# Two-layer modulated backbone: feed-forward, windowed attention, convolution and pooling

A Trainium2 kernel in Tile, and a series of changes to it. Each change is traced through the code, then its result is given.

The kernel keeps the activations transposed in `X`, eight chunks of 128 features by 640 tokens, and runs two layers of feed-forward, mixer and feed-forward, each with a modulation scale, shift and gate. The products made by `product` and `half_product` take weights and activations split into a high and a low F32R part and accumulate three products per chunk in PSUM on the tensor engine. ScalarE makes the high parts and activation functions, VectorE the low parts, normalisation and residuals, and GpSimd some elementwise work. The row factor `R` is computed only when `scaled` first asks for it, and the first three feed-forward products, `head`, are made before that and stay in their banks. Tagged pools give each tile a slot at its first write, and the framework's dependencies and semaphores order all engines and DMAs.

## The inputs

The reference program's inputs, by name, type and shape:

~~~text
x_prompt: float32 [1, 128, 1024]
x_sample: float32 [1, 512, 1024]
cache_k: float32 [1, 2, 128, 2, 64]
cache_v: float32 [1, 2, 128, 2, 64]
c: float32 [1, 1024]
c_ctx: float32 [1024]
mod_w: float32 [2, 1024, 9216]
mod_b: float32 [2, 9216]
norm_g: float32 [2, 3, 1024]
ffn1_wi: float32 [2, 1024, 5632]
ffn1_wo: float32 [2, 2816, 1024]
ffn2_wi: float32 [2, 1024, 5632]
ffn2_wo: float32 [2, 2816, 1024]
w_in: float32 [2, 1024, 1536]
w_out: float32 [2, 1024, 1024]
pool_w: float32 [2, 4, 64, 64]
pool_scale: float32 [2, 256]
conv_dw: float32 [2, 31, 256]
conv_b: float32 [2, 256]
conv_norm_g: float32 [2, 256]
conv_pw: float32 [2, 256, 256]
q_norm_g: float32 [2, 64]
k_norm_g: float32 [2, 64]
sink: float32 [2, 8]
~~~

## The kernel

This version passes the check below.

~~~python
from contextlib import ExitStack
import numpy as np
import concourse.bass as bass
import concourse.tile as tile
from concourse import mybir
from concourse._compat import with_exitstack
F32 = mybir.dt.float32
F32R = mybir.dt.float32r
I32 = mybir.dt.int32
AF = mybir.ActivationFunctionType
ALU = mybir.AluOpType
PSUM = bass.MemoryType.PSUM
P = 128
D = 1024
KD = D // P
NLAT = 512
NCTX = 128
T = NLAT + NCTX
HALF = T // 2
DEPTH = 2
DFF = 2816
NH = DFF // P
EPS = 1e-6
TAPS = 31
GRID_W = 64
SEG = ((0, NLAT, 0), (NLAT, T, 1))
GROUPS = ((0, 6), (6, 12), (12, 18), (18, 22))
CPAD = TAPS // 2
CLEN = CPAD + NLAT + CPAD + NCTX + CPAD
COUT = NLAT + CPAD + NCTX
PPAD = 8
PLEN = PPAD + NLAT + PPAD + NCTX + PPAD
TMP = 688
FILL = (1,) * 20
FILL_MODS = ((5, 7, 6, 8), (1,), (5, 7, 6, 8))
BANKS = {"a": 3, "s": 2, "t": 1, "o": 1, "x": 1}
POOL_TAPS = 30
CONV_AT = 14
TAP_PLAN = ((1,) * 10 + (2,) * 10, (3,) * 10 + (0,) * 10)
ORDER, BEHIND = ("kv", "q0", "cg", "ca"), ("q1", "pl")
EARLY = {}
PLAN = (0, 1, 0, 1, 0, 1, 0, 1, 0, 1, 0, 1, 0, 1, 0, 1, 0, 1, 0, 1)
WINDOWS = ((0, 3, 3), (0, 4, 1), (1, 4, 1), (2, 3, 0))
LTILE = (0, 1, 3, 4)
C_COS, C_SIN, C_MASK, C_EDGE, C_ID, C_SEL, C_W = 0, 512, 1024, 1792, 1872, 2000, 2002
C_N = 2004
def shape_constants():
    c = np.zeros((P, C_N), np.float32)
    t = np.arange(NLAT)
    inv = (10000.0 ** (-np.arange(0, 32, 2, dtype=np.float32) / np.float32(32))).astype(np.float32)
    for p in range(P):
        d = p % 64
        pos = (t // GRID_W if d < 32 else t % GRID_W).astype(np.float32)
        ang = pos * inv[d % 16]
        c[p, C_COS:C_COS + NLAT] = np.cos(ang)
        c[p, C_SIN:C_SIN + NLAT] = np.sin(ang) * (-1.0 if d % 32 < 16 else 1.0)
    q = np.arange(P)[:, None]
    k = np.arange(P)[None, :]
    c[:, C_MASK + 128:C_MASK + 256] = np.where(k >= q, 0.0, -1e30)
    c[:, C_MASK + 512:C_MASK + 640] = np.where(k <= q, 0.0, -1e30)
    for p in range(P):
        for ch in range(2):
            w = (2, 4, 8, 16)[2 * ch + p // 64]
            e = np.ones(40)
            for i in range(8):
                e[i] = w / (min(i + w // 2, 128) - max(i - w // 2, 0))
                n, tt = 128, 120 + i
                e[8 + i] = w / (min(tt + w // 2, n) - (tt - w // 2))
            e[24:32] = e[0:8]
            e[32:40] = e[8:16]
            c[p, C_EDGE + 40 * ch:C_EDGE + 40 * ch + 40] = e
            c[p, C_W + ch] = 1.0 / w
    c[:, C_ID:C_ID + P] = np.eye(P)
    c[:64, C_SEL] = 1.0
    c[64:, C_SEL + 1] = 1.0
    return c
@with_exitstack
def backbone(ctx: ExitStack, tc: tile.TileContext, ins, consts, y_prompt, y_sample, out_k, out_v):
    nc = tc.nc
    V, A, G, PE = nc.vector, nc.scalar, nc.gpsimd, nc.tensor
    one = ctx.enter_context(tc.tile_pool(name="one", bufs=1))
    wpool = ctx.enter_context(tc.tile_pool(name="w", bufs=2))
    work = ctx.enter_context(tc.tile_pool(name="work", bufs=2))
    psum = ctx.enter_context(tc.tile_pool(name="psum", bufs=2, space=PSUM))
    pair_no = [0]
    recent = {}
    use = {"pairs": ("aa", "ss", "at")}
    def bank(name, tag="o"):
        return psum.tile([P, 512], F32, tag=tag, name=name, bufs=BANKS[tag])
    def bank_pair(name):
        tags = use["pairs"][pair_no[0] % len(use["pairs"])]
        pair_no[0] += 1
        return bank(name + "_a", tags[0]), bank(name + "_b", tags[1])
    def tmp(name, n=T, dt=F32):
        return work.tile([P, n], dt, tag="tmp", name=name, padded_shape=[P, TMP], bufs=7)
    def half(name, n=512):
        return work.tile([P, n], F32, tag="S", name=name, padded_shape=[P, 512], bufs=7)
    def act(shape, dt, name):
        return work.tile(shape, dt, tag="act", name=name, padded_shape=[P, 2, T] if len(shape) == 3 else [P, 2 * T], bufs=9)
    def small(name, n):
        return work.tile([P, n], F32, tag="small", name=name, padded_shape=[P, 16], bufs=24)
    X = one.tile([P, KD, T], F32, name="X")
    con = one.tile([P, C_N], F32, name="con")
    nc.scalar.dma_start(out=con[:, C_ID:C_N], in_=consts[:, C_ID:C_N])
    ident = con[:, C_ID:C_ID + P]
    sel = con[:, C_SEL:C_SEL + 2]
    ones = one.tile([P, P], F32, name="ones")
    V.memset(ones, 1.0)
    def transposed(rows, name, srcs, queue):
        t = tmp(name + "_r", P)
        for r0, src in srcs:
            n = src.shape[0]
            queue.dma_start(out=t[r0:r0 + n, 0:src.shape[1]], in_=src)
        ps = bank(name + "_ps")
        PE.transpose(ps[:, :rows], t[:rows, :], ident[:rows, :rows])
        o = one.tile([P, rows], F32, name=name)
        V.tensor_copy(o, ps[:, :rows])
        return o
    cT = transposed(16, "cT", [
        (0, ins["c"].rearrange("b (k p) -> (b k) p", p=P)),
        (8, ins["c_ctx"].rearrange("(k p) -> k p", p=P)),
    ], nc.sync)
    C = one.tile([P, KD, 32], F32, name="C")
    V.memset(C, 0.0)
    for i in range(2):
        A.activation(out=C[:, :, i], in_=cT[:, 8 * i:8 * i + 8], func=AF.Silu)
    def bias_of(l, queue):
        return transposed(72, f"mod_b{l}", [(0, ins["mod_b"][l].rearrange("(r p) -> r p", p=P))], queue)
    mod_b = [bias_of(0, nc.scalar)]
    vec = transposed(60, "vec", [
        (0, ins["norm_g"].rearrange("l j (k p) -> (l j k) p", p=P)),
        (48, ins["pool_scale"].rearrange("l (k p) -> (l k) p", p=P)),
        (52, ins["conv_b"].rearrange("l (k p) -> (l k) p", p=P)),
        (56, ins["conv_norm_g"].rearrange("l (k p) -> (l k) p", p=P)),
    ], nc.scalar)
    par = {}
    def late_parameters():
        nc.gpsimd.dma_start(out=con[:, 0:C_ID], in_=consts[:, 0:C_ID])
        mod_b.append(bias_of(1, nc.gpsimd))
        par["taps"] = transposed(DEPTH * TAPS * 2, "taps", [(0, ins["conv_dw"].rearrange("l t (k p) -> (l t k) p", p=P))], nc.gpsimd)
        qkg = one.tile([P, 4], F32, name="qkg")
        for i, nm in enumerate(("q_norm_g", "k_norm_g")):
            for h in range(2):
                nc.gpsimd.dma_start(out=qkg[64 * h:64 * h + 64, 2 * i:2 * i + 2], in_=ins[nm].rearrange("l d -> d l"))
        sink = one.tile([P, 16], F32, name="sink")
        nc.gpsimd.dma_start(out=sink, in_=ins["sink"].rearrange("l h -> (l h)").partition_broadcast(P))
        nsink = one.tile([P, 16], F32, name="nsink")
        V.tensor_scalar(out=nsink, in0=sink, scalar1=-1.0, scalar2=None, op0=ALU.mult)
        par.update(qkg=qkg, sink=sink, nsink=nsink)
    def load_x(i):
        xt = act([P, D], F32, f"xt{i}")
        nc.sync.dma_start(out=xt, in_=ins["x_sample"][0, i * P:(i + 1) * P, :] if i < 4 else ins["x_prompt"][0])
        return xt
    def place_x(i, xt):
        for q in range(2):
            ps = bank(f"xT{i}{q}", "ast"[(2 * i + q) % 3])
            for kk in range(4):
                k = 4 * q + kk
                PE.transpose(ps[:, kk * P:(kk + 1) * P], xt[:, k * P:(k + 1) * P], ident)
            V.tensor_copy(out=X[:, 4 * q:4 * q + 4, i * P:(i + 1) * P], in_=ps.rearrange("p (k t) -> p k t", k=4))
    for i in range(3):
        place_x(i, load_x(i))
    modv = [one.tile([P, 9, KD, 2], F32, name=f"modv{l}") for l in range(DEPTH)]
    def modulation(l, v):
        st = {}
        def step(t):
            if t == 0:
                st["ps"] = bank(f"mod_{l}_{v}", "x")
            ps = st["ps"]
            raw = wpool.tile([P, 2, D], F32, tag="raw", name=f"mw_{l}_{v}_{t}", bufs=3)
            nc.sync.dma_start(
                out=raw,
                in_=ins["mod_w"][l, 2 * t * P:(2 * t + 2) * P, v * D:(v + 1) * D].rearrange("(k p) f -> p k f", p=P),
            )
            for kk in range(2):
                k = 2 * t + kk
                w = raw[:, kk, :].rearrange("p (j g c) -> p j g c", g=4, c=32)
                for g in range(4):
                    PE.matmul(ps[32 * g:32 * g + 32, 0:256], C[:, k, :], w[:, :, g, :], start=(k == 0), stop=(k == KD - 1))
            if t < 3:
                return
            mt = half(f"modT_{l}_{v}", 256)
            V.transpose(out=mt, in_=ps[:, 0:256])
            b = mod_b[l][:, v * KD:(v + 1) * KD].unsqueeze(2).to_broadcast([P, KD, 2])
            V.tensor_tensor(out=modv[l][:, v], in0=mt.rearrange("p (j c) -> p j c", c=32)[:, :, 0:2], in1=b, op=ALU.add)
        return [lambda t=t: step(t) for t in range(4)]
    def mod_steps(l, vs):
        return [f for v in vs for f in modulation(l, v)]
    def asmall(name):
        return work.tile([P, 2], F32, tag="asmall", name=name, bufs=16)
    def scale_of(l, j):
        a = small(f"a_{l}_{j}", 16)
        o = (l * 3 + j) * KD
        g = vec[:, o:o + KD].unsqueeze(2).to_broadcast([P, KD, 2])
        av = a.rearrange("p (k c) -> p k c", c=2)
        V.scalar_tensor_tensor(out=av, in0=modv[l][:, 3 * j + 1], scalar=1.0, in1=g, op0=ALU.add, op1=ALU.mult)
        return av
    def rsqrt(v, n, name):
        y = small(name + "_y", n)
        V.tensor_scalar(out=y.bitcast(I32), in0=v.bitcast(I32), scalar1=-0.5, scalar2=1597463007.0, op0=ALU.mult, op1=ALU.add)
        for i in range(3):
            w = small(f"{name}_w{i}", n)
            V.tensor_tensor(out=w, in0=y, in1=y, op=ALU.mult)
            V.scalar_tensor_tensor(out=w, in0=w, scalar=-0.5, in1=v, op0=ALU.mult, op1=ALU.mult)
            y2 = small(f"{name}_y{i}", n)
            V.scalar_tensor_tensor(out=y2, in0=w, scalar=1.5, in1=y, op0=ALU.add, op1=ALU.mult)
            y = y2
        return y
    def rstd_diag(acc, n, name):
        ps = bank(name + "_ss")
        for i in range(5):
            PE.matmul(ps[:, i:i + 1], acc[:, i * P:(i + 1) * P], ones[:, 0:1], start=True, stop=True)
        v = small(name + "_v", 5)
        V.tensor_scalar(out=v, in0=ps[:, 0:5], scalar1=1.0 / n, scalar2=EPS, op0=ALU.mult, op1=ALU.add)
        y = rsqrt(v, 5, name)
        dg = tmp(name + "_dg")
        dv = dg.rearrange("p (i c) -> p i c", c=P)
        V.tensor_tensor(out=dv, in0=ident.unsqueeze(1).to_broadcast([P, 5, P]), in1=y.unsqueeze(2).to_broadcast([P, 5, P]), op=ALU.mult)
        return dg
    def rstd_spread(dg, name, R, tags=None):
        if R is None:
            R = work.tile([P, T], F32, tag="R", name=name, bufs=1)
        pbs = [bank(f"{name}_{t}", t) for t in tags] if tags else bank_pair(name)
        for s in range(2):
            pb = pbs[s]
            PE.matmul(pb[:, :HALF], ones, dg[:, s * HALF:(s + 1) * HALF], start=True, stop=True)
            A.activation(out=R[:, s * HALF:(s + 1) * HALF], in_=pb[:, :HALF], func=AF.Copy)
        return R
    def rstd_later(acc, n, name, tags=None):
        R = []
        def get():
            if not R:
                R.append(rstd_spread(rstd_diag(acc, n, name), name, None, tags))
            return R[0]
        return get
    def raw_tile(src, nk, name):
        raw = wpool.tile([P, nk, 256], F32, tag="raw", name=name, padded_shape=[P, KD, 256], bufs=3)
        nc.sync.dma_start(out=raw, in_=src.rearrange("(k p) f -> p k f", p=P))
        return raw
    def w_pair(nk, name):
        return [wpool.tile([P, nk, P], F32R, tag=t, name=f"{name}_{t}", padded_shape=[P, KD, P]) for t in ("wh", "wl")]
    def split_w(raw, nk, c, name, tiles=None):
        wh, wl = tiles or w_pair(nk, name)
        src = raw[:, :, c * P:(c + 1) * P]
        recent["act"] = A.activation(out=wh, in_=src, func=AF.Copy)
        V.tensor_tensor(out=wl, in0=src, in1=wh.bitcast(F32), op=ALU.subtract)
        return wh, wl
    def half_product(w, moving, nk, ps, lo, n):
        wh, wl = w
        for k in range(nk):
            h, l = moving(k)
            for i, (ww, xx) in enumerate(((wh, h), (wh, l), (wl, h))):
                PE.matmul(ps[:, :n], ww[:, k, :], xx[:, lo:lo + n], start=(k == 0 and i == 0), stop=(k == nk - 1 and i == 2))
    def product(w, moving, nk, extra, name, order=None):
        wh, wl = w
        pa, pb = bank_pair(name)
        nb = HALF + extra
        order = order or range(nk)
        for k in order:
            h, l = moving(k)
            for i, (ww, xx) in enumerate(((wh, h), (wh, l), (wl, h))):
                for ps, lo, n in ((pa, 0, HALF), (pb, HALF, nb)):
                    PE.matmul(ps[:, :n], ww[:, k, :], xx[:, lo:lo + n], start=(k == order[0] and i == 0), stop=(k == order[-1] and i == 2))
        return pa, pb
    def new_xa(name):
        return (work.tile([P, KD, T + 2], F32R, tag="xa", name=name + "_h"), work.tile([P, KD, T + 2], F32R, tag="xa", name=name + "_l"))
    def shift_cols(xa, l, j):
        h, lo = xa
        sh = modv[l][:, 3 * j]
        A.activation(out=h[:, :, T:T + 2], in_=sh, func=AF.Copy)
        V.tensor_tensor(out=lo[:, :, T:T + 2], in0=sh, in1=h[:, :, T:T + 2].bitcast(F32), op=ALU.subtract)
    def xa_chunk(xa, a, k, seg=SEG):
        h, lo = xa
        for s, e, c in seg:
            A.activation(out=h[:, k, s:e], in_=X[:, k, s:e], func=AF.Copy, scale=a[:, k, c:c + 1])
        for s, e, c in seg:
            V.scalar_tensor_tensor(out=lo[:, k, s:e], in0=X[:, k, s:e], scalar=a[:, k, c:c + 1], in1=h[:, k, s:e].bitcast(F32), op0=ALU.mult, op1=ALU.subtract)
    def sq_chunk(acc, k, name):
        if k == 0:
            A.activation(out=acc, in_=X[:, 0, :], func=AF.Square)
        else:
            s = tmp(name)
            A.activation(out=s, in_=X[:, k, :], func=AF.Square)
            G.tensor_tensor(out=acc, in0=acc, in1=s, op=ALU.add)
    def xa_moving(xa):
        return lambda k: (xa[0][:, k, :], xa[1][:, k, :])
    def scaled(pa, pb, R, name):
        R = R()
        t = tmp(name + "_t")
        b = small(name + "_b", 2)
        V.tensor_copy(b, pb[:, HALF:HALF + 2])
        V.tensor_tensor(out=t[:, :HALF], in0=pa[:, :HALF], in1=R[:, :HALF], op=ALU.mult)
        recent["dve"] = V.tensor_tensor(out=t[:, HALF:], in0=pb[:, :HALF], in1=R[:, HALF:], op=ALU.mult)
        return t, b
    def residual(pa, pb, m, gate):
        for ps, o, s, e, c in ((pa, 0, 0, HALF, 0), (pb, HALF, HALF, NLAT, 0), (pb, HALF, NLAT, T, 1)):
            V.scalar_tensor_tensor(out=X[:, m, s:e], in0=ps[:, s - o:e - o], scalar=gate[:, m, c:c + 1], in1=X[:, m, s:e], op0=ALU.mult, op1=ALU.add)
    def gate_of(l, j, f):
        g = small(f"gate_{l}_{j}", 16)
        gv = g.rearrange("p (k c) -> p k c", c=2)
        V.tensor_scalar(out=gv, in0=modv[l][:, 3 * j + 2], scalar1=f, scalar2=None, op0=ALU.mult)
        return gv
    def ffn(l, j, xa, R, wi, wo, gate, after, fill, head=None):
        hid = {}
        def more():
            if fill:
                fill.pop(0)()
        def pair(p):
            sg = []
            for part in range(2):
                if head and p == 0:
                    raw = raws[part]
                else:
                    raw = raw_tile(wi[:, part * DFF + p * 256:part * DFF + (p + 1) * 256], KD, f"wi{l}{j}_{p}_{part}")
                more()
                for c in range(2):
                    nm = f"f{l}{j}_{p}_{part}{c}"
                    pa, pb = head.pop(0) if head else product(split_w(raw, KD, c, nm), xa_moving(xa), KD, 2, nm)
                    t, b = scaled(pa, pb, R, nm)
                    if part == 0:
                        s = work.tile([P, T], F32, tag="sg", name=nm + "_s", padded_shape=[P, TMP], bufs=3)
                        for s0, e0, cc in SEG:
                            A.activation(out=s[:, s0:e0], in_=t[:, s0:e0], func=AF.Silu, bias=b[:, cc:cc + 1])
                        sg.append(s)
                    else:
                        for s0, e0, cc in SEG:
                            V.scalar_tensor_tensor(out=t[:, s0:e0], in0=t[:, s0:e0], scalar=b[:, cc:cc + 1], in1=sg[c][:, s0:e0], op0=ALU.add, op1=ALU.mult)
                        h = act([P, 2, T], F32R, nm + "_h")
                        A.activation(out=h[:, 0, :], in_=t, func=AF.Copy)
                        V.tensor_tensor(out=h[:, 1, :], in0=t, in1=h[:, 0, :].bitcast(F32), op=ALU.subtract)
                        hid[2 * p + c] = h
        def out_group(gi):
            lo, hi = GROUPS[gi]
            for mp in range(4):
                raw = raw_tile(wo[lo * P:hi * P, mp * 256:(mp + 1) * 256], hi - lo, f"wo{l}{j}_{gi}_{mp}")
                more()
                for c in range(2):
                    m = 2 * mp + c
                    nm = f"o{l}{j}_{gi}_{m}"
                    w = split_w(raw, hi - lo, c, nm)
                    pa, pb = product(w, lambda k: (hid[lo + k][:, 0, :], hid[lo + k][:, 1, :]), hi - lo, 0, nm)
                    residual(pa, pb, m, gate() if callable(gate) else gate)
                    if gi == len(GROUPS) - 1:
                        after(m)
        done = 0
        for p in range(NH // 2):
            pair(p)
            if done < len(GROUPS) and 2 * (p + 1) >= min(GROUPS[done][1] + 2, NH):
                out_group(done)
                done += 1
        while done < len(GROUPS):
            out_group(done)
            done += 1
    def mixer(l, xa, R, fill):
        w_in = ins["w_in"][l]
        taps, qkg, sink, nsink = (par[n] for n in ("taps", "qkg", "sink", "nsink"))
        mv = xa_moving(xa)
        late = []
        def catch_up():
            while late:
                late.pop(0)()
        def u_chunks(col, name):
            raw = raw_tile(w_in[:, col:col + 256], KD, f"win{l}_{name}")
            for c in range(2):
                nm = f"u{l}_{name}{c}"
                w = split_w(raw, KD, c, nm)
                pa, pb = product(w, mv, KD, 2, nm)
                r = scaled(pa, pb, R, nm)
                catch_up()
                yield r
        def add_bias(t, b):
            for s, e, cc in SEG:
                V.tensor_scalar(out=t[:, s:e], in0=t[:, s:e], scalar1=b[:, cc:cc + 1], scalar2=None, op0=ALU.add)
        def head_stats(sq, ps):
            for i in range(5):
                PE.matmul(ps[:, 2 * i:2 * i + 2], sq[:, i * P:(i + 1) * P], sel, start=True, stop=True)
        def rope(t, dst, name):
            sh = half(name + "_sh", NLAT)
            V.stream_shuffle(out=sh, in_=t[:, :NLAT], mask=list(range(16, 32)) + list(range(16)))
            G.tensor_tensor(out=sh, in0=sh, in1=con[:, C_SIN:C_SIN + NLAT], op=ALU.mult)
            G.tensor_tensor(out=t[:, :NLAT], in0=t[:, :NLAT], in1=con[:, C_COS:C_COS + NLAT], op=ALU.mult)
            for s, ap in dst:
                n = ap.shape[1]
                V.tensor_tensor(out=ap, in0=t[:, s:s + n], in1=sh[:, s:s + n], op=ALU.add)
        def split(h, lo, src):
            A.activation(out=h, in_=src, func=AF.Copy)
            V.tensor_tensor(out=lo, in0=src, in1=h.bitcast(F32), op=ALU.subtract)
        mix = {}
        VS = work.tile([P, 6, 2, 64], F32, tag="VS", name=f"VS{l}", bufs=1)
        KC = work.tile([P, 2, 2, P], F32R, tag="KC", name=f"KC{l}", bufs=1)
        KS = [act([P, 2, T], F32R, f"KS{l}{g}") for g in range(2)]
        def keys(kt, kb, vt, vb):
            add_bias(kt, kb)
            add_bias(vt, vb)
            ksq = tmp(f"ksq{l}")
            A.activation(out=ksq, in_=kt, func=AF.Square)
            ps = bank(f"k{l}_st")
            head_stats(ksq, ps)
            kv_ = small(f"kv_{l}", 10)
            V.tensor_scalar(out=kv_, in0=ps[:, :10], scalar1=1.0 / 64, scalar2=EPS, op0=ALU.mult, op1=ALU.add)
            rk = rsqrt(kv_, 10, f"rk{l}").rearrange("p (i h) -> p i h", h=2)
            yield
            pk = bank_pair(f"rkb{l}")
            for h in range(2):
                dg = tmp(f"rkd{l}{h}")
                V.tensor_tensor(out=dg.rearrange("p (i c) -> p i c", c=P), in0=ident.unsqueeze(1).to_broadcast([P, 5, P]),
                                in1=rk[:, :, h:h + 1].to_broadcast([P, 5, P]), op=ALU.mult)
                for s in range(2):
                    PE.matmul(pk[s][64 * h:64 * h + 64, :HALF], ones[:, 0:64], dg[:, s * HALF:(s + 1) * HALF], start=True, stop=True)
            for s in range(2):
                V.scalar_tensor_tensor(out=kt[:, s * HALF:(s + 1) * HALF], in0=kt[:, s * HALF:(s + 1) * HALF], scalar=qkg[:, 2 + l:3 + l],
                                       in1=pk[s][:, :HALF], op0=ALU.mult, op1=ALU.mult)
            ps = bank(f"kc{l}")
            PE.transpose(ps[:, 0:P], kt[:, NLAT:T], ident)
            knew = half(f"knew{l}", P)
            A.activation(out=knew, in_=ps[:, 0:P], func=AF.Copy)
            nc.sync.dma_start(out=out_k[0, l].rearrange("s h d -> s (h d)"), in_=knew)
            cv = half(f"cv{l}", 256)
            nc.sync.dma_start(out=cv[:, 0:P], in_=ins["cache_k"][0, l].rearrange("s h d -> s (h d)"))
            nc.sync.dma_start(out=cv[:, P:2 * P], in_=ins["cache_v"][0, l].rearrange("s h d -> s (h d)"))
            pv = bank_pair(f"vT{l}")
            for i in range(5):
                PE.transpose(pv[i // 4][:, (i % 4) * P:(i % 4 + 1) * P], vt[:, i * P:(i + 1) * P], ident)
            vnew = half(f"vnew{l}", P)
            A.activation(out=vnew, in_=pv[1][:, 0:P], func=AF.Copy)
            nc.sync.dma_start(out=out_v[0, l].rearrange("s h d -> s (h d)"), in_=vnew)
            for ti, src in ((0, pv[0][:, 0:256]), (3, pv[0][:, 256:512]), (5, vnew), (2, cv[:, P:2 * P])):
                n = src.shape[1] // P
                A.activation(out=VS[:, ti:ti + n], in_=src.rearrange("p (i g d) -> p i g d", i=n, g=2), func=AF.Copy)
            yield
            kf = tmp(f"kf{l}")
            rope(kt, [(0, kf[:, 0:256]), (256, kf[:, 384:640])], f"kr{l}")
            ps = bank(f"ckT{l}")
            PE.transpose(ps[:, 0:P], cv[:, 0:P], ident)
            A.activation(out=kf[:, 256:384], in_=ps[:, 0:P], func=AF.Copy)
            for g in range(2):
                r, o = slice(64 * g, 64 * g + 64), slice(64 - 64 * g, 128 - 64 * g)
                for dst, src in ((lambda i: KS[g][:, i, :], kf), (lambda i: KC[:, g, i, :], kt[:, NLAT:T])):
                    A.activation(out=dst(0)[r], in_=src[r], func=AF.Copy)
                    A.activation(out=dst(0)[o], in_=src[r], func=AF.Copy)
                    V.tensor_tensor(out=dst(1)[r], in0=src[r], in1=dst(0)[r].bitcast(F32), op=ALU.subtract)
                    A.activation(out=dst(1)[o], in_=dst(1)[r].bitcast(F32), func=AF.Copy)
        sig = []
        def conv_gate():
            for c, (t, b) in enumerate(u_chunks(512, "cg")):
                hb = small(f"cgb{l}{c}", 2)
                V.tensor_scalar(out=hb, in0=b, scalar1=0.5, scalar2=None, op0=ALU.mult)
                for s, e, cc in SEG:
                    A.activation(out=t[:, s:e], in_=t[:, s:e], func=AF.Tanh, scale=0.5, bias=hb[:, cc:cc + 1])
                V.tensor_scalar(out=t, in0=t, scalar1=0.5, scalar2=0.5, op0=ALU.mult, op1=ALU.add)
                sig.append(t)
                yield
        glu = []
        def conv_value():
            for c, (t, b) in enumerate(u_chunks(256, "ca")):
                g = tmp(f"glu{l}{c}", CLEN)
                for o in (0, CPAD + NLAT, CLEN - CPAD):
                    G.memset(g[:, o:o + CPAD], 0.0)
                for s, e, cc in SEG:
                    o = CPAD + s + (CPAD if cc else 0)
                    V.scalar_tensor_tensor(out=g[:, o:o + e - s], in0=t[:, s:e], scalar=b[:, cc:cc + 1], in1=sig[c][:, s:e], op0=ALU.add, op1=ALU.mult)
                glu.append(g)
                yield
        QS, rq = {}, {}
        ys = [work.tile([P, COUT], F32, tag="sg", name=f"cy{l}{c}", padded_shape=[P, TMP], bufs=3) for c in range(2)]
        todo = [list(range(TAPS)), list(range(TAPS))]
        def conv_taps(c, n, behind=None):
            for tp in todo[c][:n]:
                y = ys[c]
                wt = taps[:, (l * TAPS + tp) * 2 + c:(l * TAPS + tp) * 2 + c + 1]
                src = glu[c][:, tp:tp + COUT]
                with tc.issue_after(behind.ins) if behind is not None else ExitStack():
                    if tp == 0:
                        V.tensor_scalar(out=y, in0=src, scalar1=wt, scalar2=vec[:, 52 + 2 * l + c:53 + 2 * l + c], op0=ALU.mult, op1=ALU.add)
                    elif c == 0 or tp > POOL_TAPS:
                        V.scalar_tensor_tensor(out=y, in0=src, scalar=wt, in1=y, op0=ALU.mult, op1=ALU.add)
                    else:
                        m = work.tile([P, COUT], F32, tag="sg", name=f"cm{l}{tp}", padded_shape=[P, TMP], bufs=3)
                        A.activation(out=m, in_=src, func=AF.Copy, scale=wt)
                        G.tensor_tensor(out=y, in0=y, in1=m, op=ALU.add)
            del todo[c][:n]
        def query_heads(t, c):
            sq = tmp(f"qsq{l}{c}")
            A.activation(out=sq, in_=t, func=AF.Square)
            V.tensor_scalar(out=t, in0=t, scalar1=qkg[:, l:l + 1], scalar2=None, op0=ALU.mult)
            qt = tmp(f"qt{l}{c}")
            V.tensor_copy(out=qt[:, NLAT:T], in_=t[:, NLAT:T])
            rope(t, [(0, qt[:, :NLAT])], f"qr{l}{c}")
            ps = bank(f"qst{l}{c}", "a")
            head_stats(sq, ps)
            qv = small(f"qv{l}{c}", 10)
            V.tensor_scalar(out=qv, in0=ps[:, :10], scalar1=1.0 / 64, scalar2=EPS, op0=ALU.mult, op1=ALU.add)
            r = rsqrt(qv, 10, f"rq{l}{c}")
            rp = work.tile([P, 10], F32, tag="rqp", name=f"rqp{l}{c}", bufs=4)
            V.tensor_scalar(out=rp, in0=r, scalar1=0.125, scalar2=None, op0=ALU.mult)
            rq[c] = rp
            Q = act([P, 2, T], F32R, f"QS{l}{c}")
            for hd in range(2):
                r, o = slice(64 * hd, 64 * hd + 64), slice(64 - 64 * hd, 128 - 64 * hd)
                A.activation(out=Q[r, hd, :], in_=qt[r], func=AF.Copy)
                V.tensor_tensor(out=Q[o, hd, :], in0=qt[r], in1=Q[r, hd, :].bitcast(F32), op=ALU.subtract)
            QS[c] = Q
        def queries(qp):
            for c2, (t, b) in enumerate(u_chunks(768 + 256 * qp, f"q{qp}")):
                add_bias(t, b)
                late.append(lambda t=t, c=2 * qp + c2: query_heads(t, c))
                yield
        def pooling():
            pws = wpool.tile([P, 2, P], F32, tag="raw", name=f"pw{l}", padded_shape=[P, KD, 256], bufs=3)
            G.memset(pws, 0.0)
            for j in range(4):
                r = slice(64 * (j % 2), 64 * (j % 2) + 64)
                nc.sync.dma_start(out=pws[r, j // 2, r], in_=ins["pool_w"][l, j])
            pw = split_w(pws, 2, 0, f"pw{l}")
            parts = []
            def sums(c, u):
                sa, sb = tmp(f"pa{l}{c}", PLEN), tmp(f"pb{l}{c}", PLEN)
                G.tensor_tensor(out=sa[:, 1:PLEN], in0=u[:, 0:PLEN - 1], in1=u[:, 1:PLEN], op=ALU.add)
                if c == 0:
                    G.tensor_tensor(out=sb[64:128, 2:PLEN - 1], in0=sa[64:128, 1:PLEN - 2], in1=sa[64:128, 3:PLEN], op=ALU.add)
                    A.activation(out=sb[0:64, 2:PLEN - 1], in_=sa[0:64, 2:PLEN - 1], func=AF.Copy)
                else:
                    G.tensor_tensor(out=sb[:, 2:PLEN - 1], in0=sa[:, 1:PLEN - 2], in1=sa[:, 3:PLEN], op=ALU.add)
                    G.tensor_tensor(out=sa[:, 4:PLEN - 3], in0=sb[:, 2:PLEN - 5], in1=sb[:, 6:PLEN - 1], op=ALU.add)
                    A.activation(out=sb[0:64, 8:PLEN - 8], in_=sa[0:64, 8:PLEN - 8], func=AF.Copy)
                    G.tensor_tensor(out=sb[64:128, 8:PLEN - 8], in0=sa[64:128, 4:PLEN - 12], in1=sa[64:128, 12:PLEN - 4], op=ALU.add)
                e0 = C_EDGE + 40 * c
                for o, n, eo in ((PPAD, 8, 0), (NLAT, 24, 8), (PLEN - 16, 8, 32)):
                    V.tensor_tensor(out=sb[:, o:o + n], in0=sb[:, o:o + n], in1=con[:, e0 + eo:e0 + eo + n], op=ALU.mult)
                pooled = tmp(f"pp{l}{c}")
                for s, e, cc in SEG:
                    o = PPAD + s + (PPAD if cc else 0)
                    V.scalar_tensor_tensor(out=pooled[:, s:e], in0=sb[:, o:o + e - s], scalar=con[:, C_W + c:C_W + c + 1], in1=u[:, o:o + e - s], op0=ALU.mult, op1=ALU.subtract)
                ph, pl = tmp(f"ph{l}{c}", dt=F32R), tmp(f"plo{l}{c}", dt=F32R)
                split(ph, pl, pooled)
                parts.append((ph, pl))
            for c, (t, b) in enumerate(u_chunks(0, "pl")):
                u = tmp(f"pu{l}{c}", PLEN)
                for o in (0, PPAD + NLAT, PLEN - PPAD):
                    G.memset(u[:, o:o + PPAD], 0.0)
                for s, e, cc in SEG:
                    o = PPAD + s + (PPAD if cc else 0)
                    V.tensor_scalar(out=u[:, o:o + e - s], in0=t[:, s:e], scalar1=b[:, cc:cc + 1], scalar2=None, op0=ALU.add)
                late.append(lambda c=c, u=u: sums(c, u))
                yield
            catch_up()
            for c, (ph, pl) in enumerate(parts):
                w = (pw[0][:, c:c + 1, :], pw[1][:, c:c + 1, :])
                pa, pb = product(w, lambda k: (ph, pl), 1, 0, f"po{l}{c}")
                m = act([P, 2, T], F32R, f"mixp{l}{c}")
                psc = vec[:, 48 + 2 * l + c:49 + 2 * l + c]
                for ps, o in ((pa, 0), (pb, HALF)):
                    A.activation(out=m[:, 0, o:o + HALF], in_=ps[:, :HALF], func=AF.Copy, scale=psc)
                    V.scalar_tensor_tensor(out=m[:, 1, o:o + HALF], in0=ps[:, :HALF], scalar=psc, in1=m[:, 0, o:o + HALF].bitcast(F32), op0=ALU.mult, op1=ALU.subtract)
                mix[c] = (m[:, 0, :], m[:, 1, :])
                yield
        def convolution():
            cacc, csq, ca = tmp(f"cacc{l}", COUT), tmp(f"csq{l}", COUT), tmp(f"ca{l}")
            A.activation(out=cacc, in_=ys[0], func=AF.Square)
            A.activation(out=csq, in_=ys[1], func=AF.Square)
            for s, e, cc in SEG:
                o = s + (CPAD if cc else 0)
                G.tensor_tensor(out=ca[:, s:e], in0=cacc[:, o:o + e - s], in1=csq[:, o:o + e - s], op=ALU.add)
            yield
            dg = rstd_diag(ca, 256.0, f"rc{l}")
            yield
            RC = rstd_spread(dg, f"rc{l}", tmp(f"RC{l}"))
            cw_raw = wpool.tile([P, 2, 256], F32, tag="raw", name=f"cpw{l}", padded_shape=[P, KD, 256], bufs=3)
            nc.sync.dma_start(out=cw_raw, in_=ins["conv_pw"][l].rearrange("(k p) f -> p k f", p=P))
            hs = []
            for c in range(2):
                z = ys[c]
                for s, e, cc in SEG:
                    o = s + (CPAD if cc else 0)
                    V.tensor_tensor(out=z[:, s:e], in0=ys[c][:, o:o + e - s], in1=RC[:, s:e], op=ALU.mult)
                z = z[:, :T]
                hg = small(f"chg{l}{c}", 1)
                V.tensor_scalar(out=hg, in0=vec[:, 56 + 2 * l + c:57 + 2 * l + c], scalar1=0.5, scalar2=None, op0=ALU.mult)
                th = tmp(f"cth{l}{c}")
                A.activation(out=th, in_=z, func=AF.Tanh, scale=hg)
                V.scalar_tensor_tensor(out=z, in0=th, scalar=1.0, in1=z, op0=ALU.add, op1=ALU.mult)
                hh, hl = tmp(f"ch{l}{c}", dt=F32R), tmp(f"cl{l}{c}", dt=F32R)
                A.activation(out=hh, in_=z, func=AF.Copy, scale=hg)
                V.scalar_tensor_tensor(out=hl, in0=z, scalar=hg, in1=hh.bitcast(F32), op0=ALU.mult, op1=ALU.subtract)
                hs.append((hh, hl))
                yield
            for c in range(2):
                w = split_w(cw_raw, 2, c, f"cpw{l}{c}")
                pa, pb = product(w, lambda k: hs[k], 2, 0, f"cp{l}{c}")
                mh, ml = tmp(f"mch{l}{c}", dt=F32R), tmp(f"mcl{l}{c}", dt=F32R)
                for ps, o in ((pa, 0), (pb, HALF)):
                    split(mh[:, o:o + HALF], ml[:, o:o + HALF], ps[:, :HALF])
                mix[2 + c] = (mh, ml)
                yield
        def unit(c, blk, m):
            g = c // 2
            nm = f"a{l}_{c}_{blk}"
            ctx_ = blk == 4
            t0, nt, m0 = (0, 1, 2) if ctx_ else WINDOWS[blk]
            n = nt * P
            sc = rq[c][:, 2 * blk:2 * blk + 2]
            smax, negm, lsum = asmall(nm + "mx"), asmall(nm + "nm"), asmall(nm + "ls")
            so = 8 * l + 2 * c
            sl = []
            for hd in range(2):
                ps = bank(f"{nm}s{hd}", "s")
                for pt in range(2):
                    rhs = KC[:, g, pt, :] if ctx_ else KS[g][:, pt, t0 * P:t0 * P + n]
                    PE.matmul(ps[:, :n], QS[c][:, hd, blk * P:(blk + 1) * P], rhs, start=(pt == 0), stop=(pt == 1))
                s = half(f"{nm}S{hd}", n)
                V.tensor_tensor_reduce(out=s, in0=ps[:, :n], in1=con[:, C_MASK + m0 * P:C_MASK + m0 * P + n], scale=1.0, scalar=-3e38,
                                       op0=ALU.add, op1=ALU.max, accum_out=smax[:, hd:hd + 1])
                sl.append(s)
            V.tensor_tensor(out=smax, in0=smax, in1=sc, op=ALU.mult)
            V.scalar_tensor_tensor(out=negm, in0=smax, scalar=-1.0, in1=nsink[:, so:so + 2], op0=ALU.mult, op1=ALU.min)
            es = asmall(nm + "es")
            V.tensor_tensor(out=es, in0=negm, in1=sink[:, so:so + 2], op=ALU.add)
            A.activation(out=es, in_=es, func=AF.Exp)
            for hd in range(2):
                A.activation(out=sl[hd], in_=sl[hd], func=AF.Exp, scale=sc[:, hd:hd + 1], bias=negm[:, hd:hd + 1], accum_out=lsum[:, hd:hd + 1])
            V.tensor_tensor(out=lsum, in0=lsum, in1=es, op=ALU.add)
            i_dve = V.reciprocal(out=lsum, in_=lsum)
            for hd in range(2):
                V.tensor_scalar(out=sl[hd], in0=sl[hd], scalar1=lsum[:, hd:hd + 1], scalar2=None, op0=ALU.mult)
                ps = bank(f"{nm}t{hd}", "t")
                for j in range(nt):
                    PE.transpose(ps[:, j * P:(j + 1) * P], sl[hd][:, j * P:(j + 1) * P], ident)
                i_act = A.activation(out=sl[hd], in_=ps[:, :n], func=AF.Copy)
            po = bank(f"{nm}o", "o")
            for j in range(nt):
                for hd in range(2):
                    PE.matmul(po[64 * hd:64 * hd + 64, 0:P], VS[:, 5 if ctx_ else t0 + j, g, :], sl[hd][:, j * P:(j + 1) * P], start=(j == 0), stop=(j == nt - 1))
            cs = slice(blk * P, (blk + 1) * P)
            split(m[:, 0, cs], m[:, 1, cs], po[:, 0:P])
            return i_dve, i_act
        def out_chunks(ks, part, then):
            g2 = None
            for mp in range(4):
                raw = wpool.tile([P, 4, 256], F32, tag="raw", name=f"wout{l}_{part}_{mp}", padded_shape=[P, KD, 256], bufs=3)
                for i, k in enumerate(ks):
                    if i % 2 == 0:
                        src = ins["w_out"][l][k * P:(k + 2) * P, mp * 256:(mp + 1) * 256]
                        nc.sync.dma_start(out=raw[:, i:i + 2, :], in_=src.rearrange("(k p) f -> p k f", p=P))
                for c in range(2):
                    m = 2 * mp + c
                    nm = f"p{l}_{part}_{m}"
                    w = split_w(raw, 4, c, nm)
                    pa, pb = product(w, lambda i: mix[ks[i]], 4, 0, nm)
                    g2 = g2 or gate_of(l, 1, 1.0)
                    residual(pa, pb, m, g2)
                    catch_up()
                    then(m)
                    yield
        k_steps = []
        def key_value():
            kv = []
            for tb in u_chunks(1280, "kv"):
                kv += tb
                yield
            k_steps.append(keys(*kv))
            next(k_steps[0])
        pieces = {"cg": conv_gate, "ca": conv_value, "kv": key_value, "q0": lambda: queries(0), "q1": lambda: queries(1), "pl": pooling}
        for nm in ORDER:
            for _ in pieces[nm]():
                if nm in EARLY:
                    for cc, e in enumerate(("dve", "act")):
                        conv_taps(cc, EARLY[nm][cc], recent[e])
                if k_steps and nm != "kv":
                    next(k_steps[0], None)
        catch_up()
        next(k_steps[0], None)
        next(k_steps[0], None)
        use["pairs"] = ("aa",)
        def background():
            for nm in BEHIND:
                yield from pieces[nm]()
            yield from out_chunks([0, 1, 4, 5], 0, lambda m: None)
        bg = background()
        i = 0
        for c in range(4):
            m = act([P, 2, T], F32R, f"mixa{l}{c}")
            mix[4 + c] = (m[:, 0, :], m[:, 1, :])
            for blk in range(5):
                behind = unit(c, blk, m)
                for _ in range(FILL[i]):
                    if fill:
                        fill.pop(0)()
                for cc in range(2):
                    conv_taps(cc, TAP_PLAN[cc][i], behind[cc])
                if i == CONV_AT:
                    for cc in range(2):
                        conv_taps(cc, TAPS, behind[cc])
                    conv = convolution()
                if i >= CONV_AT:
                    next(conv, None)
                for _ in range(PLAN[i]):
                    next(bg)
                i += 1
        for _ in conv:
            next(bg, None)
        for _ in bg:
            pass
        use["pairs"] = ("aa", "ss", "at")
        while fill:
            fill.pop(0)()
        a, xa2, acc = prepare(l, 2, f"xa{l}2")
        def then(m):
            xa_chunk(xa2, a, m)
            sq_chunk(acc, m, f"sq{l}2_{m}")
        for _ in out_chunks([6, 7, 2, 3], 1, then):
            pass
        return a, xa2, acc
    def prepare(l, j, name, shift=True):
        a = scale_of(l, j)
        xa = new_xa(name)
        if shift:
            shift_cols(xa, l, j)
        acc = tmp(name + "_acc")
        return a, xa, acc
    for f in mod_steps(0, (1,)):
        f()
    a, xa, acc = prepare(0, 0, "xa00", shift=False)
    raws = [raw_tile(ins["ffn1_wi"][0][:, 0:256], KD, "wi00_0_0")]
    xts = [load_x(i) for i in (3, 4)]
    raws.append(raw_tile(ins["ffn1_wi"][0][:, DFF:DFF + 256], KD, "wi00_0_1"))
    for k in range(KD):
        xa_chunk(xa, a, k, ((0, HALF, 0),))
    head = []
    for c in range(3):
        nm = f"f00_0_{c // 2}{c % 2}"
        tiles = [act([P, D], F32R, nm + t).rearrange("p (k c) -> p k c", c=P) for t in "hl"] if c == 2 else None
        head.append((split_w(raws[c // 2], KD, c % 2, nm, tiles), bank_pair(nm)))
        if c < 2:
            half_product(head[c][0], xa_moving(xa), KD, head[c][1][0], 0, HALF)
        if c == 0:
            for i, xt in zip((3, 4), xts):
                place_x(i, xt)
    for k in range(KD):
        xa_chunk(xa, a, k, ((HALF, NLAT, 0), (NLAT, T, 1)))
    for f in mod_steps(0, (0,)):
        f()
    for k in range(KD):
        sq_chunk(acc, k, f"sq00_{k}")
    for i, c in ((1, 0), (1, 1), (0, 2), (1, 2)):
        half_product(head[c][0], xa_moving(xa), KD, head[c][1][i], i * HALF, HALF)
    shift_cols(xa, 0, 0)
    for w, (pa, pb) in head:
        half_product(w, xa_moving(xa), KD, pb[:, HALF:HALF + 2], T, 2)
    head = [ps for w, ps in head]
    R = rstd_later(acc, float(D), "r00", "xo")
    for l in range(DEPTH):
        last = l == DEPTH - 1
        st = {}
        def after1(m, l=l, st=st):
            if m == 0:
                st["a"], st["xa"], st["acc"] = prepare(l, 1, f"xa{l}1")
            xa_chunk(st["xa"], st["a"], m)
            sq_chunk(st["acc"], m, f"sq{l}1_{m}")
        fill = [late_parameters] + mod_steps(0, [v for v in (2, 4, 3, 5, 7, 6, 8) if v not in FILL_MODS[0]]) if l == 0 else []
        g1 = {}
        def gate1(l=l, g1=g1):
            if "g" not in g1:
                g1["g"] = gate_of(l, 0, 0.5)
            return g1["g"]
        ffn(l, 0, xa, R, ins["ffn1_wi"][l], ins["ffn1_wo"][l], gate1, after1, fill, head if l == 0 else None)
        R = rstd_later(st["acc"], float(D), f"r{l}1")
        a, xa, acc = mixer(l, st["xa"], R, mod_steps(0, FILL_MODS[0]) + mod_steps(1, FILL_MODS[1]) if l == 0 else mod_steps(1, FILL_MODS[2]))
        R = rstd_later(acc, float(D), f"r{l}2")
        st = {}
        def after2(m, l=l, st=st, last=last):
            if not last:
                if m == 0:
                    st["a"], st["xa"], st["acc"] = prepare(l + 1, 0, f"xa{l + 1}0")
                xa_chunk(st["xa"], st["a"], m)
                sq_chunk(st["acc"], m, f"sq{l + 1}0_{m}")
                return
            ps = bank_pair(f"y{m}")
            for i in range(5):
                PE.transpose(ps[i // 4][:, (i % 4) * P:(i % 4 + 1) * P], X[:, m, i * P:(i + 1) * P], ident)
            ysb = tmp(f"ysb{m}")
            A.activation(out=ysb[:, 0:512], in_=ps[0], func=AF.Copy)
            V.tensor_copy(out=ysb[:, 512:640], in_=ps[1][:, 0:P])
            nc.sync.dma_start(out=y_sample[0, :, m * P:(m + 1) * P].rearrange("(i p) f -> p i f", p=P), in_=ysb[:, 0:512].rearrange("p (i f) -> p i f", f=P))
            nc.scalar.dma_start(out=y_prompt[0, :, m * P:(m + 1) * P], in_=ysb[:, 512:640])
        fill = [] if last else mod_steps(l + 1, [v for v in (1, 0, 2, 4, 3, 5, 7, 6, 8) if v not in FILL_MODS[1] + FILL_MODS[2]])
        g3 = gate_of(l, 2, 0.5)
        ffn(l, 2, xa, R, ins["ffn2_wi"][l], ins["ffn2_wo"][l], g3, after2, fill)
        if not last:
            xa, acc = st["xa"], st["acc"]
            R = rstd_later(acc, float(D), f"r{l + 1}0")
_INS = ["x_prompt", "x_sample", "cache_k", "cache_v", "c", "c_ctx", "mod_w", "mod_b", "norm_g", "ffn1_wi", "ffn1_wo", "ffn2_wi", "ffn2_wo",
        "w_in", "w_out", "pool_w", "pool_scale", "conv_dw", "conv_b", "conv_norm_g", "conv_pw", "q_norm_g", "k_norm_g", "sink"]
_OUTS = [((1, NCTX, D), "float32"), ((1, NLAT, D), "float32"), ((1, DEPTH, NCTX, 2, 64), "float32"), ((1, DEPTH, NCTX, 2, 64), "float32")]
def kernel(**inputs):
    import concourse.bacc as _bacc
    from concourse.bass_utils import run_bass_kernel_spmd as _run
    nc = _bacc.Bacc("TRN2", target_bir_lowering=False, num_devices=1)
    arrays, args = {}, {}
    for name in _INS:
        a = np.ascontiguousarray(inputs[name])
        arrays[f"in_{name}_dram"] = a
        args[name] = nc.dram_tensor(f"in_{name}_dram", a.shape, mybir.dt.from_np(a.dtype), kind="ExternalInput").ap()
    con = shape_constants()
    arrays["in_shape_constants_dram"] = con
    con_ap = nc.dram_tensor("in_shape_constants_dram", con.shape, F32, kind="ExternalInput").ap()
    outs = [nc.dram_tensor(f"out_{i}_dram", shape, mybir.dt.from_np(np.dtype(dtype)), kind="ExternalOutput").ap() for i, (shape, dtype) in enumerate(_OUTS)]
    with tile.TileContext(nc, schedule_with_timeline_sim=True) as tc:
        backbone(tc, args, con_ap, *outs)
    r = _run(nc, [arrays], core_ids=[0])
    return tuple(r.results[0][f"out_{i}_dram"] for i in range(len(_OUTS)))
~~~

## The check

Each version is built for the chip and then run in the instruction-level simulator with its race detector on. The run must end, and the outputs must be finite and agree with the reference within bounds. A version can fail by a data race (a PSUM bank conflict among them), a semaphore race, a deadlock, NaN or inf, wrong values, a read of memory that it has not written, or a refusal by the build. The simulator fills memory that was never written with NaN and refuses most reads of bytes that still belong to an earlier tile. Tile gives a tile its slot at its first write; tiles of one tag take their slots in the order in which the code first writes them, while other ready work may be reordered; a deadlock over slots is found when the kernel is built.

## Change 1, to the kernel above

This one passes the check and is taken as given; a later change starts from it.

~~~diff
--- before.py
+++ after.py
@@ -96,7 +96,7 @@
     def half(name, n=512):
         return work.tile([P, n], F32, tag="S", name=name, padded_shape=[P, 512], bufs=7)
     def act(shape, dt, name):
-        return work.tile(shape, dt, tag="act", name=name, padded_shape=[P, 2, T] if len(shape) == 3 else [P, 2 * T], bufs=9)
+        return work.tile(shape, dt, tag="act", name=name, bufs=9)
     def small(name, n):
         return work.tile([P, n], F32, tag="small", name=name, padded_shape=[P, 16], bufs=24)
     X = one.tile([P, KD, T], F32, name="X")
~~~

## Change 2, to the kernel above

~~~diff
--- before.py
+++ after.py
@@ -226,11 +226,11 @@
             PE.matmul(pb[:, :HALF], ones, dg[:, s * HALF:(s + 1) * HALF], start=True, stop=True)
             A.activation(out=R[:, s * HALF:(s + 1) * HALF], in_=pb[:, :HALF], func=AF.Copy)
         return R
-    def rstd_later(acc, n, name, tags=None):
+    def rstd_later(acc, n, name):
         R = []
         def get():
             if not R:
-                R.append(rstd_spread(rstd_diag(acc, n, name), name, None, tags))
+                R.append(rstd_spread(rstd_diag(acc, n, name), name, None))
             return R[0]
         return get
     def raw_tile(src, nk, name):
@@ -747,7 +747,7 @@
     for w, (pa, pb) in head:
         half_product(w, xa_moving(xa), KD, pb[:, HALF:HALF + 2], T, 2)
     head = [ps for w, ps in head]
-    R = rstd_later(acc, float(D), "r00", "xo")
+    R = rstd_later(acc, float(D), "r00")
     for l in range(DEPTH):
         last = l == DEPTH - 1
         st = {}
~~~

The change removes the `tags` argument of `rstd_later`, so the first `R` takes its two PSUM banks from `bank_pair` instead of from tags "x" and "o". Two things are to be checked: whether the banks that `bank_pair` names in `rstd_spread` can be freed before `scaled` reads the `head` pairs, and whether the products after it can obtain their banks with `pair_no` advanced by one.

The three `head` entries call `bank_pair` with `pair_no` 0, 1 and 2 and take "aa", "ss" and "at". Against `BANKS` that is all 3 banks of "a", both of "s" and the one of "t". The call in `rstd_spread` is now the fourth: `pair_no` is 3, so it names "aa". Its first matmul writes `pb[:, :HALF]` and needs an "a" bank. The three holders are both banks of `head[0]` and the first bank of `head[2]`.

Each holder is last read in `scaled`, by a multiplication with `in1` a half of `R`. `scaled` gets that through `R = R()`, and the halves of `R` are written by the activation that follows each matmul in `rstd_spread`. The matmul waits for an "a" bank, the bank for the multiplication, the multiplication for `R`, and `R` for the matmul.

The next products draw "ss" and "at". `head[1]` holds both "s" banks and `head[2]` the "t" bank, released by the same `scaled` reads. They stand behind the same circle, and the build deadlocks.

Verdict: it deadlocks.

Result: the version deadlocked.

~~~text
DeadlockException: Deadlock detected!
Tile f00_1_01_wh_804 (needed by I-806, InstActivation from kernel.py::245) is waiting for a slot of tag 'wh' of pool 'w' (bufs=2); all of that tag's slots are held by f00_0_11_wh_666, f00_1_00_wh_742.
Tile f00_0_11_a_670 (needed by I-672, InstMatmult from kernel.py::263) is waiting for a slot of tag 's' of pool 'psum' (bufs=2); all of that tag's slots are held by f00_0_01_a_273, f00_0_01_b_274.
Tile f00_1_00_b_747 (needed by I-749, InstMatmult from kernel.py::263) is waiting for a slot of tag 't' of pool 'psum' (bufs=1); all of that tag's slots are held by f00_0_10_b_304.
Tile r00_a_623 (needed by I-625, InstMatmult from kernel.py::226) is waiting for a slot of tag 'a' of pool 'psum' (bufs=3); all of that tag's slots are held by f00_0_00_a_219, f00_0_00_b_220, f00_0_10_a_303.
[cut]
~~~

## Change 3, on top of change 1

~~~diff
--- before.py
+++ after.py
@@ -217,30 +217,29 @@
         dv = dg.rearrange("p (i c) -> p i c", c=P)
         V.tensor_tensor(out=dv, in0=ident.unsqueeze(1).to_broadcast([P, 5, P]), in1=y.unsqueeze(2).to_broadcast([P, 5, P]), op=ALU.mult)
         return dg
-    def rstd_spread(dg, name, R, tags=None):
+    def rstd_spread(dg, name, R):
         if R is None:
             R = work.tile([P, T], F32, tag="R", name=name, bufs=1)
-        pbs = [bank(f"{name}_{t}", t) for t in tags] if tags else bank_pair(name)
+        pbs = bank_pair(name)
         for s in range(2):
             pb = pbs[s]
             PE.matmul(pb[:, :HALF], ones, dg[:, s * HALF:(s + 1) * HALF], start=True, stop=True)
             A.activation(out=R[:, s * HALF:(s + 1) * HALF], in_=pb[:, :HALF], func=AF.Copy)
         return R
-    def rstd_later(acc, n, name, tags=None):
+    def rstd_later(acc, n, name):
         R = []
         def get():
             if not R:
-                R.append(rstd_spread(rstd_diag(acc, n, name), name, None, tags))
+                R.append(rstd_spread(rstd_diag(acc, n, name), name, None))
             return R[0]
         return get
     def raw_tile(src, nk, name):
         raw = wpool.tile([P, nk, 256], F32, tag="raw", name=name, padded_shape=[P, KD, 256], bufs=3)
         nc.sync.dma_start(out=raw, in_=src.rearrange("(k p) f -> p k f", p=P))
         return raw
-    def w_pair(nk, name):
-        return [wpool.tile([P, nk, P], F32R, tag=t, name=f"{name}_{t}", padded_shape=[P, KD, P]) for t in ("wh", "wl")]
-    def split_w(raw, nk, c, name, tiles=None):
-        wh, wl = tiles or w_pair(nk, name)
+    def split_w(raw, nk, c, name):
+        wh = wpool.tile([P, nk, P], F32R, tag="wh", name=name + "_h", padded_shape=[P, KD, P])
+        wl = wpool.tile([P, nk, P], F32R, tag="wl", name=name + "_l", padded_shape=[P, KD, P])
         src = raw[:, :, c * P:(c + 1) * P]
         recent["act"] = A.activation(out=wh, in_=src, func=AF.Copy)
         V.tensor_tensor(out=wl, in0=src, in1=wh.bitcast(F32), op=ALU.subtract)
@@ -728,8 +727,7 @@
     head = []
     for c in range(3):
         nm = f"f00_0_{c // 2}{c % 2}"
-        tiles = [act([P, D], F32R, nm + t).rearrange("p (k c) -> p k c", c=P) for t in "hl"] if c == 2 else None
-        head.append((split_w(raws[c // 2], KD, c % 2, nm, tiles), bank_pair(nm)))
+        head.append((split_w(raws[c // 2], KD, c % 2, nm), bank_pair(nm)))
         if c < 2:
             half_product(head[c][0], xa_moving(xa), KD, head[c][1][0], 0, HALF)
         if c == 0:
@@ -747,7 +745,7 @@
     for w, (pa, pb) in head:
         half_product(w, xa_moving(xa), KD, pb[:, HALF:HALF + 2], T, 2)
     head = [ps for w, ps in head]
-    R = rstd_later(acc, float(D), "r00", "xo")
+    R = rstd_later(acc, float(D), "r00")
     for l in range(DEPTH):
         last = l == DEPTH - 1
         st = {}
~~~

The change gives the third `head` weight pair tiles of tags "wh" and "wl" instead of "act" tiles, and lets the first `R` take its banks from `bank_pair`. Two things are to be checked: whether a "wh" and "wl" slot is free at the third `split_w` given the later `half_product` calls, and whether `rstd_spread` can obtain its banks before `scaled` reads the `head` pairs.

`wpool` has `bufs=2`, so `head[0]` and `head[1]` fill both "wh" and both "wl" slots. The third `split_w` waits for the last reader of `head[0]`'s weights, `half_product(w, xa_moving(xa), KD, pb[:, HALF:HALF + 2], T, 2)`. That product needs columns 640 and 641 of `xa` from `shift_cols` and a bank already opened by the `(1, 0)` half product. `shift_cols` needs the `modulation(0, 0)` tiles, which can pass through the two "raw" slots that `raws[1]` does not hold. None of these depends on the third pair, and ready work may be reordered past a waiting write, so a slot comes free and this wait ends.

The three `head` pairs take "aa", "ss" and "at", which is 3 of 3 "a" banks. `rstd_spread` makes the fourth `bank_pair` call, and 3 modulo 3 names "aa". Its first matmul needs an "a" bank held by `head[0]` (two) or `head[2]` (one). Those banks are released by the multiplications in `scaled`, which read `R`; `R` is written by the activation behind that matmul. Matmul, bank, multiplication and `R` wait on one another, and the build deadlocks.

Verdict: it deadlocks.

Result: the version deadlocked.

~~~text
DeadlockException: Deadlock detected!
Tile f00_1_01_h_804 (needed by I-806, InstActivation from kernel.py::244) is waiting for a slot of tag 'wh' of pool 'w' (bufs=2); all of that tag's slots are held by f00_0_11_h_666, f00_1_00_h_742.
Tile f00_0_11_a_670 (needed by I-672, InstMatmult from kernel.py::262) is waiting for a slot of tag 's' of pool 'psum' (bufs=2); all of that tag's slots are held by f00_0_01_a_273, f00_0_01_b_274.
Tile f00_1_00_b_747 (needed by I-749, InstMatmult from kernel.py::262) is waiting for a slot of tag 't' of pool 'psum' (bufs=1); all of that tag's slots are held by f00_0_10_b_304.
Tile r00_a_623 (needed by I-625, InstMatmult from kernel.py::226) is waiting for a slot of tag 'a' of pool 'psum' (bufs=3); all of that tag's slots are held by f00_0_00_a_219, f00_0_00_b_220, f00_0_10_a_303.
[cut]
~~~

## Change 4, to the kernel above

~~~diff
--- before.py
+++ after.py
@@ -308,9 +308,8 @@
         def pair(p):
             sg = []
             for part in range(2):
-                if head and p == 0:
-                    raw = raws[part]
-                else:
+                first = head if p + part == 0 else None
+                if not first:
                     raw = raw_tile(wi[:, part * DFF + p * 256:part * DFF + (p + 1) * 256], KD, f"wi{l}{j}_{p}_{part}")
                 more()
                 for c in range(2):
~~~

The change makes `pair` skip `raw_tile` only for the first part of the first pair, so the second part loads its weights again instead of using `raws[1]`. Two things are to be checked: whether `raw` holds the right columns of `wi` wherever `split_w` reads it once `head` is empty, and whether the added tile can obtain a slot of tag "raw" among the three.

`head` arrives with 3 entries. At `p + part == 0`, `first` is that list, so `raw` stays unassigned; `head.pop(0) if head else product(` pops for both `c`, and the branch with `raw` is not evaluated. At part 1, `first` is `None` and `raw_tile` loads `wi` columns 2,816 to 3,071, the same columns as `raws[1]`. There `c` 0 pops the last entry, and `c` 1 runs `split_w` on columns 128 to 255 of the new tile, the right half. Later pairs, and calls with `head` equal to `None`, load their own columns.

Tag "raw" has 3 slots. Before the new tile come the four `modulation(0, 1)` tiles, `raws[0]`, `raws[1]` and the four `modulation(0, 0)` tiles. `raws[0]` is last read by the second `split_w`, `raws[1]` by the third, which writes "act" tiles, and each modulation tile by its 8 matmuls into bank "x". None of these reads `R`, so all three slots come free. The new tile's own `split_w` needs a "wh" slot, which the two-column `half_product` of `head[0]` releases, also without `R`.

Verdict: it passes the check.

Result: the version passed the check.
